# A change to a kernel

A Trainium2 kernel in Tile for eight cores. Each change is traced through the code before it is run; then its result is given, and at the end why.

## The inputs

From the reference program:

~~~python
D_MODEL = 1024
BATCH = 1
SEQ = 256
DEPTH = 1
N_META = 16
CONV_W = D_MODEL // 2
CONV_GROUPS = 8
LRU_W = D_MODEL // 2
LRU_HEADS = 8
D_MIX = CONV_W + LRU_W
D_IN = 2 * CONV_W + 2 * LRU_W
CONV_K = 31
LRU_CONV_K = 4
RG_C = 8.0
N_EXPERTS = 32
TOP_K = 4
D_EXPERT = D_MODEL
SWIGLU_ALPHA = 1.702
SWIGLU_LIMIT = 7.0
NORM_EPS = 1e-6
LN_EPS = 1e-5
kernel_name = "hymba_conformer_rglru_moe_block"
_drawn_inputs = setup_float32
def setup_float32(seed: int = 0) -> dict:
    key = jax.random.key(0)
    ks = jax.random.split(key, 24)
    f32 = jnp.float32
    L = DEPTH
    nrm = lambda k, shape, fan_in: jax.random.normal(k, shape, f32) * (fan_in ** -0.5)
    small = lambda k, shape, s=0.02: jax.random.normal(k, shape, f32) * s
    blk = LRU_W // LRU_HEADS
    u = jax.random.uniform(ks[14], (L, LRU_W), f32, 0.9, 0.999)
    a0 = u ** (1.0 / RG_C)
    lam = jnp.log(a0) - jnp.log1p(-a0)
    return {
        "x": jax.random.normal(ks[0], (BATCH, SEQ, D_MODEL), f32),
        "meta_tokens": jax.random.normal(ks[1], (N_META, D_MODEL), f32),
        "g_mix": 1.0 + small(ks[2], (L, D_MODEL)),
        "w_in": nrm(ks[3], (L, D_MODEL, D_IN), D_MODEL),
        "conv_dw_w": nrm(ks[4], (L, CONV_K, CONV_W), CONV_K),
        "conv_dw_b": small(ks[5], (L, CONV_W)),
        "conv_ln_g": 1.0 + small(ks[6], (L, CONV_W)),
        "conv_ln_b": small(ks[7], (L, CONV_W)),
        "lru_conv_w": nrm(ks[8], (L, LRU_CONV_K, LRU_W), LRU_CONV_K),
        "lru_conv_b": small(ks[9], (L, LRU_W)),
        "lru_wa": nrm(ks[10], (L, LRU_HEADS, blk, blk), blk),
        "lru_ba": small(ks[11], (L, LRU_W)),
        "lru_wx": nrm(ks[12], (L, LRU_HEADS, blk, blk), blk),
        "lru_bx": small(ks[13], (L, LRU_W)),
        "lru_lambda": lam,
        "w_out": nrm(ks[15], (L, D_MIX, D_MODEL), D_MIX),
        "g_ffn": 1.0 + small(ks[16], (L, D_MODEL)),
        "w_router": nrm(ks[17], (L, D_MODEL, N_EXPERTS), D_MODEL),
        "b_router": small(ks[18], (L, N_EXPERTS), 0.01),
        "w_gate_up": nrm(ks[19], (L, N_EXPERTS, D_MODEL, 2 * D_EXPERT), D_MODEL),
        "b_gate_up": small(ks[20], (L, N_EXPERTS, 2 * D_EXPERT)),
        "w_down": nrm(ks[21], (L, N_EXPERTS, D_EXPERT, D_MODEL), D_EXPERT),
        "b_down": small(ks[22], (L, N_EXPERTS, D_MODEL)),
        "g_final": 1.0 + small(ks[23], (D_MODEL,)),
    }
def setup_float32(seed=0):
    import zlib
    import numpy as np
    out = dict(_drawn_inputs(seed))
    spreads = {}
    factors = {'lru_ba': 14.985, 'lru_bx': 10.75, 'b_gate_up': 5.563, 'b_down': 6.398, 'g_final': 8.45}
    for name, (base, spread) in spreads.items():
        noise = np.random.default_rng([zlib.crc32(name.encode()), seed]).standard_normal(out[name].shape)
        drawn = base * np.exp(spread * noise) if base else spread * noise
        out[name] = __import__('jax').numpy.asarray(drawn.astype(out[name].dtype))
    for name, factor in factors.items():
        out[name] = (out[name] * factor).astype(out[name].dtype)
    return out
def setup_inputs():
    return {k: jnp.asarray(v).astype(jnp.bfloat16) for k, v in setup_float32(0).items()}
~~~

## The kernel

This version passes the check below.

~~~python
import concourse.bass as bass
import concourse.tile as tile
from concourse import mybir
A = ("core_a", "core_b", "hbm")
F32 = mybir.dt.float32
BF = mybir.dt.bfloat16
OP = mybir.AluOpType
AF = mybir.ActivationFunctionType
GROUPS = [list(range(8))]
T = 272
NM = 16
C = 64
FALLBACK = True
def input_shard_spec():
    return {
        "conv_dw_w": (None, None, A),
        "conv_dw_b": (None, A),
        "conv_ln_g": (None, A),
        "conv_ln_b": (None, A),
        "lru_conv_w": (None, None, A),
        "lru_conv_b": (None, A),
        "lru_wa": (None, A, None, None),
        "lru_ba": (None, A),
        "lru_wx": (None, A, None, None),
        "lru_bx": (None, A),
        "lru_lambda": (None, A),
        "w_out": (None, None, A),
        "w_router": (None, A, None),
        "w_gate_up": (None, A, None, None),
        "b_gate_up": (None, A, None),
        "w_down": (None, A, None, None),
        "b_down": (None, A, None),
    }
class K:
    pass
def kernel(tc, ins, outs):
    nc = tc.nc
    with (
        tc.sbuf_pool(name="const", bufs=1) as cp,
        tc.sbuf_pool(name="w", bufs=30) as wp,
        tc.psum_pool(name="ps", bufs=8) as pp,
    ):
        body(tc, nc, ins, outs, cp, wp, pp)
def body(tc, nc, ins, outs, cp, wp, pp):
    V, S, G, PE, SP = nc.vector, nc.scalar, nc.gpsimd, nc.tensor, nc.sync
    def sb(name, shape, dt, tag=None):
        return cp.tile(shape, dt, name=name, tag=tag or name)
    def ps(name, shape, dt=F32):
        return pp.tile(shape, dt, name=name, tag="ps")
    pid = SP.partition_id()
    pid_v = V.partition_id()
    warm = sb("warm", [128, 512], BF)
    V.memset(warm[:], 1.0)
    onesf = sb("onesf", [128, 128], F32)
    V.memset(onesf[:], 1.0)
    ones = warm[:, 0:128]
    ident = sb("ident", [128, 128], BF)
    G.affine_select(out=ident[:], in_=ones, pattern=[[-1, 128]], compare_op=OP.is_equal,
                    fill=0.0, base=0, channel_multiplier=1)
    identf = sb("identf", [128, 128], F32)
    G.affine_select(out=identf[:], in_=onesf[:], pattern=[[-1, 128]], compare_op=OP.is_equal,
                    fill=0.0, base=0, channel_multiplier=1)
    ssq = sb("ssq", [128, 3], F32)
    V.memset(ssq[:], 1.0)
    nh = sb("nh", [128, 7], F32)
    V.memset(nh[:, 0:6], -0.5)
    V.memset(nh[:, 6:7], 0.5)
    eps = sb("eps", [128, 1], F32)
    V.memset(eps[:], 1e-6)
    def warmup(n):
        wps = ps("wps", [128, 512])
        for _ in range(n):
            PE.matmul(wps[:], lhsT=ones, rhs=warm[:], start=True, stop=True)
    warmup(7)
    xm = sb("xm", [NM, 1024], BF)
    xt = sb("xt", [128, 2, 1024], BF, "t4a")
    x0 = ins["x"][0]
    for i in range(2):
        SP.dma_start(out=xt[:, i, :], in_=x0[i * 128:(i + 1) * 128, :])
    gro = sb("gro", [16, 128], BF)
    SP.dma_start(out=xm[:], in_=ins["meta_tokens"][:, :])
    SP.dma_start(out=gro[0:8, :], in_=ins["g_mix"][0].rearrange("(k p) -> k p", p=128))
    win = sb("win", [128, 8, 2, 128], BF, "t4b")
    w_in = ins["w_in"][0]
    for half, lo, base in ((0, 0, 0), (1, 0, 512), (0, 64, 1024), (1, 64, 1536)):
        SP.dma_start(
            out=win[:, :, half, lo:lo + 64],
            in_=w_in[:, bass.ds(pid * 64 + base, 64)].rearrange("(k p) c -> p k c", p=128),
        )
    wgu = ins["w_gate_up"][0]
    wdn = ins["w_down"][0]
    wt = {}
    flight = []
    def stream(key, src, shape=(128, 2048), view=None):
        t = wp.tile([128, 2048], BF, name="w", tag="w")
        dst = t[:] if view is None else view(t)
        bi = SP.dma_start(out=dst, in_=src)
        if len(flight) >= 3:
            tc.add_manual_dep(bi.ins, flight[-3].ins.name,
                              mybir.DependencyInfo(mybir.DependencyClass.Sync, mybir.DependencyReason.DATA),
                              reason="bounded weight queue")
        flight.append(bi)
        wt[key] = t
    def gu(e, k):
        stream(("g", e, k), wgu[e, k * 128:(k + 1) * 128, :])
    for k in range(2):
        gu(0, k)
    NR = 42
    vr = sb("vr", [NR, 128], BF)
    idx = {}
    r = 0
    for n in ("conv_dw_b", "conv_ln_g", "conv_ln_b", "lru_conv_b", "lru_ba", "lru_bx", "lru_lambda"):
        idx[n] = r
        G.dma_start(out=vr[r:r + 1, 0:64], in_=ins[n][0:1, :])
        r += 1
    cw = r
    SP.dma_start(out=vr[r:r + 31, 0:64], in_=ins["conv_dw_w"][0])
    lw = r + 31
    SP.dma_start(out=vr[lw:lw + 4, 0:64], in_=ins["lru_conv_w"][0])
    r = lw + 4
    gu(0, 2)
    wax = sb("wax", [128, 2, 64], BF)
    for q, n in enumerate(("lru_wa", "lru_wx")):
        SP.dma_start(out=wax[64:128, q, :], in_=ins[n][0, 0])
    wo = sb("wo", [128, 8, 128], BF)
    for hh in range(2):
        SP.dma_start(
            out=wo[hh * 64:hh * 64 + 64, :, :],
            in_=ins["w_out"][0, hh * 512:(hh + 1) * 512, :].rearrange("(r p) c -> p r c", p=64),
        )
    for k in range(3, 6):
        gu(0, k)
    for e in range(4):
        for k in range(8):
            if (e, k) >= (0, 6):
                gu(e, k)
    for b in range(4):
        for e in range(4):
            src = wdn[e, :, b * 256:(b + 1) * 256].rearrange("(f p) n -> p f n", p=128)
            if (b, e) == (3, 3):
                for h in range(2):
                    stream(("d", e, b, h), src[:, 4 * h:4 * h + 4, :],
                           view=lambda t: t[:, 0:1024].rearrange("p (f n) -> p f n", f=4))
            else:
                stream(("d", e, b), src, view=lambda t: t[:].rearrange("p (f n) -> p f n", f=8))
    gmp = ps("gmp", [128, 8])
    PE.matmul(gmp[:], lhsT=gro[0:8, :], rhs=ident[0:8, 0:8], start=True, stop=True)
    gmf = sb("gmf", [128, 8], F32)
    V.tensor_copy(gmf[:], gmp[:])
    junk = sb("junk", [128, 1024], BF)
    for i in range(2):
        S.activation(junk[:], xt[:, i, :], AF.Square, accum_out=ssq[:, i:i + 1])
    xmj = sb("xmj", [NM, 1024], BF, "dg")
    V.scalar_tensor_tensor(out=xmj[:], in0=xm[:], scalar=1.0, in1=xm[:], op0=OP.mult, op1=OP.mult, accum_out=ssq[0:NM, 2:3])
    rst = sb("rst", [128, 3], F32)
    V.tensor_scalar(out=rst[:], in0=ssq[:], scalar1=1.0 / 1024, scalar2=1e-6, op0=OP.mult, op1=OP.add)
    G.tensor_tensor(out=rst[:], in0=rst[:], in1=nh[:, 0:3], op=OP.pow)
    gmp = ps("gmp", [128, 8])
    PE.matmul(gmp[:], lhsT=gro[0:8, :], rhs=ident[0:8, 0:8], start=True, stop=True)
    gmf = sb("gmf", [128, 8], F32)
    V.tensor_copy(gmf[:], gmp[:])
    junk = sb("junk", [128, 1024], BF)
    for i in range(2):
        S.activation(junk[:], xt[:, i, :], AF.Square, accum_out=ssq[:, i:i + 1])
    xmj = sb("xmj", [NM, 1024], BF, "dg")
    V.scalar_tensor_tensor(out=xmj[:], in0=xm[:], scalar=1.0, in1=xm[:], op0=OP.mult, op1=OP.mult, accum_out=ssq[0:NM, 2:3])
    rst = sb("rst", [128, 3], F32)
    V.tensor_scalar(out=rst[:], in0=ssq[:], scalar1=1.0 / 1024, scalar2=1e-6, op0=OP.mult, op1=OP.add)
    G.tensor_tensor(out=rst[:], in0=rst[:], in1=nh[:, 0:3], op=OP.pow)
    G.dma_start(out=gro[8:16, :], in_=ins["g_ffn"][0].rearrange("(k p) -> k p", p=128))
    wr = sb("wr", [128, 32], BF)
    G.dma_start(out=wr[:], in_=ins["w_router"][0])
    brt = sb("brt", [1, 32], BF)
    G.dma_start(out=brt[:], in_=ins["b_router"][0:1, :])
    bgu = sb("bgu", [8, 4, 256], BF)
    G.dma_start(out=bgu[:], in_=ins["b_gate_up"][0].rearrange("e (t n) -> t e n", t=8))
    bd = sb("bd", [4, 1024], BF)
    G.dma_start(out=bd[:], in_=ins["b_down"][0])
    gfin = sb("gfin", [128, 256], BF)
    gv = ins["g_final"][:].rearrange("(b n) -> b n", b=4)
    for b in range(4):
        G.dma_start(out=gfin[b * 32:(b + 1) * 32, :], in_=gv[b:b + 1, :].to_broadcast([32, 256]))
    trif = sb("trif", [128, 128], F32, "tf")
    G.affine_select(out=trif[:], in_=onesf[:], pattern=[[1, 128]], compare_op=OP.is_gt,
                    fill=0.0, base=0, channel_multiplier=-1)
    tri = sb("tri", [128, 128], BF)
    G.tensor_copy(tri[:], trif[:])
    blk = sb("blk", [128, 128], F32)
    id32 = sb("id32", [128, 32], F32)
    G.tensor_copy(id32[0:32, :], identf[0:32, 0:32])
    for u in range(1, 4):
        G.tensor_copy(id32[u * 32:u * 32 + 32, :], identf[u * 32:u * 32 + 32, u * 32:u * 32 + 32])
    G.tensor_copy(blk[:].rearrange("p (u v) -> p u v", u=4), id32[:].unsqueeze(1).to_broadcast([128, 4, 32]))
    d8f = sb("d8f", [8, 8, C], F32, "tf")
    G.memset(d8f[:], 1.0)
    G.affine_select(out=d8f[:], in_=d8f[:], pattern=[[-1, 8], [0, C]], compare_op=OP.is_equal,
                    fill=0.0, base=0, channel_multiplier=1)
    d8 = sb("d8", [8, 8 * C], BF)
    G.tensor_copy(d8[:], d8f[:].rearrange("p a b -> p (a b)"))
    iot = sb("iot", [128, C], BF)
    G.iota(iot[:], pattern=[[1, C]], base=0, channel_multiplier=0, allow_small_or_imprecise_dtypes=True)
    zw = sb("zw", [128, 256], BF)
    G.memset(zw[:], 0.0)
    zf = sb("zf", [128, 16], F32)
    V.tensor_reduce(out=zf[:], in_=identf[:].rearrange("p (u v) -> p v u", v=16), axis=mybir.AxisListType.X, op=OP.add)
    V.tensor_copy(zw[:, 128:144], zf[:])
    e0 = sb("e0", [128, 8], F32)
    G.memset(e0[:], 0.0)
    G.memset(e0[:, 0:1], 1.0)
    xhl = sb("xhl", [128, 2, 8, T], BF, "t8")
    xh, xl = xhl[:, 0, :, :], xhl[:, 1, :, :]
    pz = [ps("pz0", [128, T]), ps("pz1", [128, T])]
    def zstep(k):
        for q, xx in enumerate((xh, xl)):
            for h in (1, 0):
                PE.matmul(pz[h][:], lhsT=win[:, k, h, :], rhs=xx[:, k, :], start=(k == 0 and q == 0), stop=(k == 7 and q == 1))
    for k in range(8):
        tp = ps("tp", [128, T], BF)
        PE.transpose(tp[:, 0:NM], xm[:, k * 128:(k + 1) * 128], ident[0:NM, 0:NM])
        for i in range(2):
            PE.transpose(tp[:, NM + i * 128:NM + (i + 1) * 128], xt[:, i, k * 128:(k + 1) * 128], ident[:])
        S.activation(xh[:, k, :], tp[:], AF.Copy, scale=gmf[:, k:k + 1])
        V.scalar_tensor_tensor(out=xl[:, k, :], in0=tp[:], scalar=gmf[:, k:k + 1], in1=xh[:, k, :],
                               op0=OP.mult, op1=OP.subtract)
        if k >= 3:
            zstep(k - 3)
    V.tensor_copy(vr[:, 64:128], vr[:, 0:64])
    pvp = ps("pvp", [128, NR])
    NRR = r
    PE.matmul(pvp[:, 0:NRR], lhsT=vr[0:NRR, :], rhs=ident[0:NRR, 0:NRR], start=True, stop=True)
    pv = sb("pv", [128, NR], F32)
    V.tensor_copy(pv[:, 0:NRR], pvp[:, 0:NRR])
    def col(n, lo, hi):
        return pv[lo:hi, idx[n]:idx[n] + 1]
    identh = sb("identh", [128, 64], F32)
    V.tensor_scalar(out=identh[0:64, :], in0=identf[0:64, 0:64], scalar1=0.5, scalar2=None, op0=OP.mult)
    V.tensor_scalar(out=identh[64:128, :], in0=identf[64:128, 64:128], scalar1=0.5, scalar2=None, op0=OP.mult)
    dg = sb("dg", [128, 31, 64], BF)
    G.tensor_tensor(
        out=dg[:],
        in0=identh[:].unsqueeze(1).to_broadcast([128, 31, 64]),
        in1=pv[:, cw:cw + 31].unsqueeze(2).to_broadcast([128, 31, 64]),
        op=OP.mult,
    )
    H = slice(64, 128)
    sm = sb("sm", [128, 16], F32)
    lam = col("lru_lambda", 64, 128)
    S.activation(sm[H, 0:1], lam, AF.Abs)
    S.activation(sm[H, 1:2], sm[H, 0:1], AF.Exp, scale=-1.0)
    G.tensor_scalar(out=sm[H, 2:3], in0=sm[H, 1:2], scalar1=1.0, scalar2=None, op0=OP.add)
    S.activation(sm[H, 3:4], sm[H, 2:3], AF.Ln)
    G.tensor_scalar(out=sm[H, 4:5], in0=sm[H, 2:3], scalar1=1.0, scalar2=None, op0=OP.subtract)
    G.tensor_scalar(out=sm[H, 5:6], in0=sm[H, 4:5], scalar1=1e-30, scalar2=None, op0=OP.max)
    V.reciprocal(sm[H, 5:6], sm[H, 5:6])
    G.tensor_tensor(out=sm[H, 5:6], in0=sm[H, 5:6], in1=sm[H, 1:2], op=OP.mult)
    G.tensor_tensor(out=sm[H, 5:6], in0=sm[H, 5:6], in1=sm[H, 3:4], op=OP.mult)
    G.tensor_scalar(out=sm[H, 6:7], in0=sm[H, 4:5], scalar1=0.0, scalar2=None, op0=OP.is_equal)
    G.tensor_tensor(out=sm[H, 6:7], in0=sm[H, 6:7], in1=sm[H, 1:2], op=OP.mult)
    G.tensor_tensor(out=sm[H, 5:6], in0=sm[H, 5:6], in1=sm[H, 6:7], op=OP.add)
    G.tensor_scalar(out=sm[H, 7:8], in0=lam, scalar1=-1.0, scalar2=0.0, op0=OP.mult, op1=OP.max)
    G.tensor_tensor(out=sm[H, 5:6], in0=sm[H, 5:6], in1=sm[H, 7:8], op=OP.add)
    G.tensor_scalar(out=sm[H, 8:9], in0=sm[H, 5:6], scalar1=-4.0, scalar2=None, op0=OP.mult)
    G.tensor_scalar(out=sm[H, 9:10], in0=sm[H, 5:6], scalar1=4.0, scalar2=None, op0=OP.mult)
    G.tensor_scalar(out=sm[H, 10:11], in0=col("lru_ba", 64, 128), scalar1=0.5, scalar2=None, op0=OP.mult)
    G.tensor_scalar(out=sm[H, 11:12], in0=col("lru_bx", 64, 128), scalar1=0.5, scalar2=None, op0=OP.mult)
    Lo = slice(0, 64)
    G.tensor_scalar(out=sm[Lo, 12:13], in0=col("conv_ln_g", 0, 64), scalar1=0.5, scalar2=None, op0=OP.mult)
    G.tensor_scalar(out=sm[Lo, 13:14], in0=col("conv_ln_b", 0, 64), scalar1=0.5, scalar2=None, op0=OP.mult)
    rbp = ps("rbp", [128, T])
    dr = sb("dr", [128, 3, 128], F32)
    for i in range(3):
        n = 128 if i < 2 else NM
        V.tensor_scalar(out=dr[0:n, i, 0:n], in0=identf[0:n, 0:n], scalar1=rst[0:n, i:i + 1], scalar2=None, op0=OP.mult)
        dst = rbp[:, NM + i * 128:NM + (i + 1) * 128] if i < 2 else rbp[:, 0:NM]
        PE.matmul(dst, lhsT=onesf[0:n, :], rhs=dr[0:n, i, 0:n], start=True, stop=True)
    rb = sb("rb", [128, T], F32)
    V.tensor_copy(rb[:], rbp[:])
    for k in range(5, 8):
        zstep(k)
    za = sb("za", [128, 3 + T], F32)
    G.memset(za[:, 0:3], 0.0)
    zb = sb("zb", [128, T], F32)
    V.tensor_tensor(out=zb[:], in0=pz[1][:], in1=rb[:], op=OP.mult)
    V.tensor_tensor(out=za[:, 3:], in0=pz[0][:], in1=rb[:], op=OP.mult)
    th = sb("th", [64, T], F32)
    S.activation(th[:], zb[Lo, :], AF.Tanh, scale=0.5)
    uc = sb("uc", [64, T], F32)
    V.scalar_tensor_tensor(out=uc[:], in0=th[:], scalar=1.0, in1=za[Lo, 3:], op0=OP.add, op1=OP.mult)
    uhl = sb("uhl", [128, 14 + T], BF)
    G.memset(uhl[:, 0:14], 0.0)
    V.tensor_copy(uhl[Lo, 14:], uc[:])
    V.tensor_tensor(out=uhl[H, 14:], in0=uc[:], in1=uhl[Lo, 14:], op=OP.subtract)
    cv = [ps("cv0", [128, 64]), ps("cv1", [128, 64])]
    for i in range(2):
        PE.matmul(cv[i][:], lhsT=ones[0:1, :], rhs=vr[0:1, 0:64], start=True, stop=False)
        for j in range(31):
            PE.matmul(cv[i][:], lhsT=uhl[:, 128 * i + j:128 * i + j + 128], rhs=dg[:, j, :], start=False, stop=(j == 30))
    st = sb("st", [128, 2, 6], F32)
    for i in range(2):
        V.bn_stats(st[:, i, :], cv[i][:])
    sta = sb("sta", [128, 8, 12], F32)
    with tc.collective(replica_groups=GROUPS, shared_outs=[sta[:]], sems=1) as cc:
        inc = cc.remote_dma_broadcast_einops(sta[:], st[:].rearrange("p a b -> p (a b)"), remote_sem=cc.sems[0], repeat="R p f -> S p R f")
        cc.wait_inc(cc.sems[0], inc, acquire=[sta[:]])
    is0 = sb("is0", [128, 1], F32)
    V.tensor_copy(is0[:], e0[:, bass.ds(pid_v, 1)])
    gfp = ps("gfp", [128, 16])
    PE.matmul(gfp[:], lhsT=gro[:], rhs=ident[0:16, 0:16], start=True, stop=True)
    gff = sb("gff", [128, 8], F32)
    V.tensor_copy(gff[:], gfp[:, 8:16])
    V.tensor_copy(sm[:, 14:15], gff[:, bass.ds(pid_v, 1)])
    wrg = sb("wrg", [128, 32], F32)
    V.tensor_scalar(out=wrg[:], in0=wr[:], scalar1=sm[:, 14:15], scalar2=None, op0=OP.mult)
    bdb = sb("bdb", [128, 2, 1024], BF)
    for pr in range(2):
        for b in range(2):
            bp = ps("bp", [128, 512])
            PE.matmul(bp[:], lhsT=d8[0:4, pr * 128:(pr + 1) * 128], rhs=bd[:, b * 512:(b + 1) * 512], start=True, stop=True)
            S.activation(bdb[:, pr, b * 512:(b + 1) * 512], bp[:], AF.Copy)
    brp = ps("brp", [128, 32])
    PE.matmul(brp[:], lhsT=ones[0:1, :], rhs=brt[:], start=True, stop=True)
    brb = sb("brb", [128, 32], F32)
    V.tensor_copy(brb[:], brp[:])
    xs = sb("xs", [128, 2, 128], BF)
    V.tensor_copy(xs[:], xt[:, :, bass.ds(pid_v * 128, 128)])
    g1 = sb("g1", [128, T], F32)
    S.activation(g1[H, :], zb[H, :], AF.Square)
    V.tensor_scalar(out=g1[H, :], in0=g1[H, :], scalar1=0.044715, scalar2=1.0, op0=OP.mult, op1=OP.add)
    V.tensor_tensor(out=g1[H, :], in0=g1[H, :], in1=zb[H, :], op=OP.mult)
    S.activation(g1[H, :], g1[H, :], AF.Tanh, scale=0.7978845608028654)
    V.scalar_tensor_tensor(out=g1[H, :], in0=g1[H, :], scalar=1.0, in1=zb[H, :], op0=OP.add, op1=OP.mult)
    lf = sb("lf", [128, T], F32)
    V.tensor_scalar(out=lf[H, :], in0=za[H, 0:T], scalar1=pv[H, lw:lw + 1], scalar2=col("lru_conv_b", 64, 128), op0=OP.mult, op1=OP.add)
    for j in range(1, 4):
        V.scalar_tensor_tensor(out=lf[H, :], in0=za[H, j:j + T], scalar=pv[H, lw + j:lw + j + 1], in1=lf[H, :], op0=OP.mult, op1=OP.add)
    lhl = sb("lhl", [128, 2, T], BF)
    V.tensor_copy(lhl[H, 0, :], lf[H, :])
    V.tensor_tensor(out=lhl[H, 1, :], in0=lf[H, :], in1=lhl[H, 0, :], op=OP.subtract)
    pg = [ps("pg0", [128, T]), ps("pg1", [128, T])]
    for q in range(2):
        for v in range(2):
            PE.matmul(pg[q][H, :], lhsT=wax[H, q, :], rhs=lhl[H, v, :], start=(v == 0), stop=(v == 1))
    tr_ = sb("tr_", [128, T], F32, "th")
    ti_ = sb("ti_", [128, T], F32, "uc")
    S.activation(tr_[H, :], pg[0][H, :], AF.Tanh, scale=0.5, bias=sm[H, 10:11])
    S.activation(ti_[H, :], pg[1][H, :], AF.Tanh, scale=0.5, bias=sm[H, 11:12])
    aa = sb("aa", [128, T], F32, "rb")
    S.activation(aa[H, :], tr_[H, :], AF.Exp, scale=sm[H, 8:9], bias=sm[H, 8:9])
    tl = sb("tl", [128, T], F32)
    S.activation(tl[H, :], tr_[H, :], AF.Tanh, scale=sm[H, 9:10], bias=sm[H, 9:10])
    a2 = sb("a2", [128, T], F32)
    V.tensor_tensor(out=a2[H, :], in0=aa[H, :], in1=aa[H, :], op=OP.mult)
    V.scalar_tensor_tensor(out=a2[H, :], in0=a2[H, :], scalar=1.0, in1=tl[H, :], op0=OP.add, op1=OP.mult)
    S.activation(a2[H, :], a2[H, :], AF.Sqrt)
    G.memset(a2[H, 0:1], 1.0)
    V.scalar_tensor_tensor(out=ti_[H, :], in0=ti_[H, :], scalar=1.0, in1=lf[H, :], op0=OP.add, op1=OP.mult)
    V.tensor_tensor(out=ti_[H, :], in0=ti_[H, :], in1=a2[H, :], op=OP.mult)
    hs = sb("hs", [128, T], F32, "za")
    V.tensor_tensor_scan(hs[H, :], aa[H, :], ti_[H, :], initial=0.0, op0=OP.mult, op1=OP.add)
    mix = sb("mix", [128, 2, 256], BF)
    V.scalar_tensor_tensor(out=hs[H, NM:], in0=hs[H, NM:], scalar=0.25, in1=g1[H, NM:], op0=OP.mult, op1=OP.mult)
    V.tensor_copy(mix[H, 0, :], hs[H, NM:])
    V.tensor_tensor(out=mix[H, 1, :], in0=hs[H, NM:], in1=mix[H, 0, :], op=OP.subtract)
    mv = sb("mv", [128, 2, 2], F32)
    lr = sb("lr", [128, 2], F32)
    for i in range(2):
        V.bn_aggr(mv[:, i, :], sta[:, :, i * 6:(i + 1) * 6])
    V.tensor_scalar(out=lr[:], in0=mv[:, :, 1], scalar1=1e-5, scalar2=None, op0=OP.add)
    G.tensor_tensor(out=lr[:], in0=lr[:], in1=nh[:, 0:2], op=OP.pow)
    xn = sb("xn", [128, 2, 64], F32)
    xnp = ps("xnp", [64, 256])
    for i in range(2):
        V.tensor_scalar(out=xn[:, i, :], in0=cv[i][:], scalar1=mv[:, i, 0:1], scalar2=lr[:, i:i + 1], op0=OP.subtract, op1=OP.mult)
        PE.transpose(xnp[:, i * 128:(i + 1) * 128], xn[:, i, :], identf[:])
    st_ = sb("st_", [64, 256], F32)
    sv_ = sb("sv_", [64, 256], F32)
    S.activation(st_[:], xnp[:], AF.Tanh, scale=sm[Lo, 12:13], bias=sm[Lo, 13:14])
    V.tensor_scalar(out=sv_[:], in0=xnp[:], scalar1=sm[Lo, 12:13], scalar2=sm[Lo, 13:14], op0=OP.mult, op1=OP.add)
    V.scalar_tensor_tensor(out=sv_[:], in0=st_[:], scalar=1.0, in1=sv_[:], op0=OP.add, op1=OP.mult)
    V.tensor_copy(mix[Lo, 0, :], sv_[:])
    V.tensor_tensor(out=mix[Lo, 1, :], in0=sv_[:], in1=mix[Lo, 0, :], op=OP.subtract)
    ev = sb("ev", [128, 8, 512], BF, "t8")
    with tc.collective(replica_groups=GROUPS, shared_outs=[ev[:]], sems=1) as cc:
        inc = cc.remote_dma_broadcast_einops(ev[:], mix[:].rearrange("p a b -> p (a b)"), remote_sem=cc.sems[0], repeat="R p f -> S p R f")
        cc.wait_inc(cc.sems[0], inc, acquire=[ev[:]])
    warmup(11)
    hTp = ps("hTp", [128, 256])
    for i in range(2):
        PE.matmul(hTp[:, i * 128:(i + 1) * 128], lhsT=xs[:, i, :], rhs=ident[:], start=(i == 0), stop=False, skip_group_check=True)
    for r in range(8):
        for q in range(2):
            PE.matmul(hTp[:], lhsT=wo[:, r, :], rhs=ev[:, r, q * 256:(q + 1) * 256], start=False, stop=(r == 7 and q == 1), skip_group_check=True)
    hT = sb("hT", [128, 2, 128], F32)
    hTv = hTp[:].rearrange("p (S i a) -> p i S a", i=2, a=16)
    S.activation(hT[:, 0, :].rearrange("p (S a) -> p S a", a=16), hTv[:, 0], AF.Copy)
    V.tensor_copy(hT[:, 1, :].rearrange("p (S a) -> p S a", a=16), hTv[:, 1])
    pk = sb("pk", [128, 66], F32)
    hb = sb("hb", [128, 256], BF)
    lgp = ps("lgp", [128, 64])
    for i in range(2):
        hp = ps("hp", [128, 128])
        PE.transpose(hp[:], hT[:, i, :], identf[:])
        S.activation(junk[:, 0:128], hp[:], AF.Square, accum_out=pk[:, 64 + i:65 + i])
        V.tensor_copy(hb[:, i * 128:(i + 1) * 128], hp[:])
    for i in range(2):
        PE.matmul(lgp[:, i * 32:(i + 1) * 32], lhsT=hT[:, i, :], rhs=wrg[:], start=True, stop=True)
    V.tensor_copy(pk[:, 0:64], lgp[:])
    epk = sb("epk", [128, 8, 66], F32, "xm")
    hall = sb("hall", [128, 8, 256], BF, "t4b")
    with tc.collective(replica_groups=GROUPS, shared_outs=[epk[:], hall[:]], sems=2) as cc:
        inc0 = cc.remote_dma_broadcast_einops(epk[:], pk[:], remote_sem=cc.sems[0], repeat="R p f -> S p R f")
        inc1 = cc.remote_dma_broadcast_einops(hall[:], hb[:], remote_sem=cc.sems[1], repeat="R p f -> S p R f")
        cc.wait_inc(cc.sems[0], inc0, acquire=[epk[:]])
        lgs = sb("lgs", [128, 2], F32)
        V.tensor_reduce(out=lgs[:], in_=epk[:, :, 64:66].rearrange("p r f -> p f r"), axis=mybir.AxisListType.X, op=OP.add)
        rr = sb("rr", [128, 2], F32)
        V.tensor_scalar(out=rr[:], in0=lgs[:], scalar1=1.0 / 1024, scalar2=1e-6, op0=OP.mult, op1=OP.add)
        G.tensor_tensor(out=rr[:], in0=rr[:], in1=nh[:, 0:2], op=OP.pow)
        cc.wait_inc(cc.sems[1], inc1, acquire=[hall[:]])
    lg = sb("lg", [128, 64], F32)
    V.tensor_reduce(out=lg[:], in_=epk[:, :, 0:64].rearrange("p r f -> p f r"), axis=mybir.AxisListType.X, op=OP.add)
    m8 = sb("m8", [128, 2, 8], F32)
    rm = sb("rm", [128, 2, 32], F32)
    ex = sb("ex", [128, 2, 32], F32)
    gt = sb("gt", [128, 2, 32], F32)
    gs = sb("gs", [128, 2], F32)
    nm = sb("nm", [128, 2], F32)
    for i in range(2):
        L = lg[:, i * 32:(i + 1) * 32]
        V.scalar_tensor_tensor(out=L, in0=L, scalar=rr[:, i:i + 1], in1=brb[:], op0=OP.mult, op1=OP.add)
        V.max(m8[:, i, :], L)
        V.tensor_scalar(out=nm[:, i:i + 1], in0=m8[:, i, 0:1], scalar1=-1.0, scalar2=None, op0=OP.mult)
        S.activation(ex[:, i, :], L, AF.Exp, bias=nm[:, i:i + 1])
        V.memset(m8[:, i, 4:8], 3.0e38)
        V.match_replace(out=rm[:, i, :], in_to_replace=m8[:, i, :], in_values=L, imm_value=-3.0e38)
        V.tensor_tensor(out=rm[:, i, :], in0=rm[:, i, :], in1=L, op=OP.not_equal)
        V.tensor_tensor(out=ex[:, i, :], in0=ex[:, i, :], in1=rm[:, i, :], op=OP.mult)
        V.tensor_reduce(out=gs[:, i:i + 1], in_=ex[:, i, :], axis=mybir.AxisListType.X, op=OP.add)
    V.reciprocal(gs[:], gs[:])
    msk = sb("msk", [128, 2, 4], BF)
    gat = sb("gat", [128, 2, 4], F32)
    for i in range(2):
        V.tensor_copy(msk[:, i, :], rm[:, i, bass.ds(pid_v * 4, 4)])
        V.tensor_scalar(out=gat[:, i, :], in0=ex[:, i, bass.ds(pid_v * 4, 4)], scalar1=gs[:, i:i + 1], scalar2=None, op0=OP.mult)
    posp = ps("posp", [128, 8])
    PE.matmul(posp[:, 0:4], lhsT=tri[:], rhs=msk[:, 0, :], start=True, stop=True, skip_group_check=True)
    PE.matmul(posp[:, 4:8], lhsT=ones[:], rhs=msk[:, 0, :], start=True, stop=False, skip_group_check=True)
    PE.matmul(posp[:, 4:8], lhsT=tri[:], rhs=msk[:, 1, :], start=False, stop=True, skip_group_check=True)
    pos = sb("pos", [128, 8], BF)
    posf = sb("posf", [128, 8], F32)
    V.tensor_scalar(out=posf[:], in0=msk[:].rearrange("p a b -> p (a b)"), scalar1=-1000.0, scalar2=1000.0, op0=OP.mult, op1=OP.add)
    V.tensor_tensor(out=pos[:], in0=posf[:], in1=posp[:], op=OP.add)
    eq = sb("eq", [128, 2, 4 * C], BF)
    sel = sb("sel", [128, 2, 4 * C], BF)
    sg = sb("sg", [128, 2, 4 * C], BF)
    for i in range(2):
        V.tensor_tensor(out=eq[:, i, :].rearrange("p (e s) -> p e s", e=4), in0=iot[:].unsqueeze(1).to_broadcast([128, 4, C]),
                        in1=pos[:, i * 4:i * 4 + 4].unsqueeze(2).to_broadcast([128, 4, C]), op=OP.is_equal)
        V.tensor_scalar(out=sel[:, i, :], in0=eq[:, i, :], scalar1=rr[:, i:i + 1], scalar2=None, op0=OP.mult)
    xg = sb("xg", [128, 8, 4 * C], BF, "t4a")
    for k in range(8):
        gp = ps("gp", [128, 4 * C])
        for i in range(2):
            PE.matmul(gp[:], lhsT=hall[:, k, i * 128:(i + 1) * 128], rhs=sel[:, i, :], start=(i == 0), stop=(i == 1))
        if k % 2:
            S.activation(xg[:, k, :], gp[:], AF.Copy, scale=gff[:, k:k + 1])
        else:
            V.tensor_scalar(out=xg[:, k, :], in0=gp[:], scalar1=gff[:, k:k + 1], scalar2=None, op0=OP.mult)
    gat_b = sb("gat_b", [128, 2, 4], BF)
    V.tensor_copy(gat_b[:], gat[:])
    for i in range(2):
        G.tensor_tensor(out=sg[:, i, :].rearrange("p (e s) -> p e s", e=4), in0=eq[:, i, :].rearrange("p (e s) -> p e s", e=4),
                        in1=gat_b[:, i, :].unsqueeze(2).to_broadcast([128, 4, C]), op=OP.mult)
    sgT = sb("sgT", [128, 2, 256], BF)
    for pr in range(2):
        for i in range(2):
            tp2 = ps("tp2", [128, 128], BF)
            PE.transpose(tp2[:], sg[:, i, pr * 128:(pr + 1) * 128], ident[:])
            S.activation(sgT[:, pr, i * 128:(i + 1) * 128], tp2[:], AF.Copy)
    hbase = sb("hbase", [128, 8, 256], BF, "t8")
    G.tensor_scalar(out=hbase[:], in0=hall[:], scalar1=is0[:], scalar2=None, op0=OP.mult)
    act = [sb(f"act{e}", [128, 8 * C], BF) for e in range(4)]
    for e in range(4):
        pgl = [ps("pgl", [128, 8 * C]), ps("pln", [128, 8 * C])]
        for q in range(2):
            PE.matmul(pgl[q][:], lhsT=bgu[:, e, :].rearrange("t (f two) -> t f two", two=2)[:, :, q], rhs=d8[:], start=True, stop=False, skip_group_check=True)
        for k in range(8):
            w = wt["g", e, k][:].rearrange("p (t f two) -> p t f two", t=8, two=2)
            for q in range(2):
                for t in range(8):
                    PE.matmul(pgl[q][:, t * C:(t + 1) * C], lhsT=w[:, t, :, q], rhs=xg[:, k, e * C:(e + 1) * C],
                              start=False, stop=(k == 7), skip_group_check=True)
        gg = cp.tile([128, 8 * C], BF, name="gg", tag="gg", bufs=2)
        ll = cp.tile([128, 8 * C], BF, name="ll", tag="ll", bufs=2)
        tt = cp.tile([128, 8 * C], BF, name="tt", tag="tt", bufs=2)
        V.tensor_scalar(out=gg[:], in0=pgl[0][:], scalar1=7.0, scalar2=0.5, op0=OP.min, op1=OP.mult)
        S.activation(tt[:], gg[:], AF.Tanh, scale=1.702)
        V.tensor_scalar(out=ll[:], in0=pgl[1][:], scalar1=7.0, scalar2=-7.0, op0=OP.min, op1=OP.max)
        V.scalar_tensor_tensor(out=gg[:], in0=ll[:], scalar=1.0, in1=gg[:], op0=OP.add, op1=OP.mult)
        V.scalar_tensor_tensor(out=act[e][:], in0=tt[:], scalar=1.0, in1=gg[:], op0=OP.add, op1=OP.mult)
    S.activation(sm[:, 15:16], act[3][:, 0:1], AF.Abs)
    S.activation(sm[:, 15:16], sm[:, 15:16], AF.Sqrt)
    NB = 4
    W = 1024 // NB
    rcv = sb("rcv", [128, NB, 2, W], BF, "dg")
    fin = sb("fin", [128, 8, W], BF, "t4a")
    ob = sb("ob", [128, W], BF)
    with tc.collective(replica_groups=GROUPS, shared_outs=[rcv[:], fin[:]], sems=NB + 1) as cc:
        for b in range(NB):
            yb = cp.tile([128, 2, W], BF, name="yb", tag="yb", bufs=NB)
            y = [ps("y0", [128, W]), ps("y1", [128, W])]
            last = b == NB - 1
            hres = [hbase[:, 2 * b:2 * b + 2, i * 128:(i + 1) * 128] for i in range(2)]
            if last:
                for i in range(2):
                    PE.matmul(y[i][:], lhsT=ident[:], rhs=hres[i], start=True, stop=False)
            for pr in range(2):
                dp = ps("dp", [128, W])
                order = [(f, u) for u in range(2) for f in range(8)] if last and pr == 1 else [(f, u) for f in range(8) for u in range(2)]
                for f, u in order:
                    e = 2 * pr + u
                    if ("d", e, b) in wt:
                        w = wt["d", e, b][:, f * W:(f + 1) * W]
                    else:
                        w = wt["d", e, b, f // 4][:, (f % 4) * W:(f % 4 + 1) * W]
                    PE.matmul(dp[u * 64:u * 64 + 64, :], lhsT=act[e][:, f * C:(f + 1) * C], rhs=w, start=(f == 0), stop=(f == 7))
                od = cp.tile([128, W], BF, name="od", tag="od", bufs=2)
                V.tensor_tensor(out=od[:], in0=dp[:], in1=bdb[:, pr, b * W:(b + 1) * W], op=OP.add)
                for i in range(2):
                    PE.matmul(y[i][:], lhsT=sgT[:, pr, i * 128:(i + 1) * 128], rhs=od[:], start=(pr == 0 and not last), stop=(pr == 1))
            if last:
                V.tensor_copy(yb[:, 0, :], y[0][:])
                S.activation(yb[:, 1, :], y[1][:], AF.Copy)
            else:
                for i in range(2):
                    V.tensor_tensor(out=yb[:, i, :].rearrange("p (u c) -> p u c", u=2), in0=y[i][:].rearrange("p (u c) -> p u c", u=2), in1=hres[i], op=OP.add)
            inc = cc.remote_dma_broadcast_einops(rcv[:, b], yb[:], remote_sem=cc.sems[b], rearrange="R (S a) i n -> S (R a) i n", sizes={"a": 16})
            cc.wait_inc(cc.sems[b], inc, acquire=[rcv[:, b]])
        yr = ps("yr", [128, W])
        for b in range(NB):
            for i in range(2):
                o = 128 - (b * 32 + i * 16)
                PE.matmul(yr[:], lhsT=zw[:, o:o + 128], rhs=rcv[:, b, i, :], start=(b == 0 and i == 0), stop=(b == NB - 1 and i == 1))
        fs = sb("fs", [128, 1], F32)
        S.activation(junk[:, 0:W], yr[:], AF.Square, accum_out=fs[:])
        fp = ps("fp", [128, 1])
        PE.matmul(fp[:], lhsT=blk[:], rhs=fs[:], start=True, stop=True)
        fr = sb("fr", [128, 1], F32)
        S.activation(fr[:], fp[:], AF.Sqrt, scale=1.0 / 1024, bias=eps[:])
        V.reciprocal(fr[:], fr[:])
        V.scalar_tensor_tensor(out=ob[:], in0=yr[:], scalar=fr[:], in1=gfin[:], op0=OP.mult, op1=OP.mult)
        inc = cc.remote_dma_broadcast_einops(fin[:], ob[:], remote_sem=cc.sems[NB], repeat="R p f -> S p R f")
        cc.wait_inc(cc.sems[NB], inc, acquire=[fin[:]])
    o = outs[0][0].rearrange("(S q) (b n) -> b q S n", S=8, b=NB)
    for b in range(NB):
        (SP if b % 2 else S).dma_start(out=o[b], in_=fin[b * 32:(b + 1) * 32, :, :])
~~~

## The check

Each version is built for the chip and then run in the instruction-level simulator with its race detector on. The run must end, and the outputs must be finite and agree with the reference within bounds. A version can fail by a data race, a semaphore race, a deadlock, NaN or inf, wrong values, a read of memory that it has not written, or a refusal by the build. The simulator fills memory that was never written with NaN and refuses most reads of bytes that still belong to an earlier tile. Tile gives a tile its slot at its first write; tiles of one tag take their slots in the order in which the code first writes them, while other ready work may be reordered; a deadlock over slots is found when the kernel is built. The race detector takes semaphore waits and drains, with what follows from them, as order. Queue order serves between TensorE's matmuls and transposes, except in the row-tile case below; on another engine it does not order a compute instruction's write after an earlier compute instruction's read, whatever the distance. It also counts as data races, when nothing orders them, two engines on one PSUM bank and 32-partition quadrant, reads included; two matmuls from different row tiles of one tiling mode into one bank and quadrant; and two Pool instructions in which different Q7 cores both read or both write the same 16 partitions, the cores being counted from each operand's start partition. A wait on an engine's compute instruction covers its earlier compute instructions. Most reads of SBUF or PSUM bytes last written under another tensor's name are refused, padding included.

## Change 1, to the kernel above

~~~diff
--- before.py
+++ after.py
@@ -50,7 +50,8 @@
     pid = SP.partition_id()
     pid_v = V.partition_id()
     warm = sb("warm", [128, 512], BF)
-    V.memset(warm[:], 1.0)
+    V.memset(warm[:, 0:128], 1.0)
+    V.memset(warm[:, 128:512], 1.0)
     onesf = sb("onesf", [128, 128], F32)
     V.memset(onesf[:], 1.0)
     ones = warm[:, 0:128]
@@ -67,11 +68,16 @@
     V.memset(nh[:, 6:7], 0.5)
     eps = sb("eps", [128, 1], F32)
     V.memset(eps[:], 1e-6)
+    sm = sb("sm", [128, 18], F32)
+    V.memset(sm[:, 16:17], 0.0)
+    S.activation(sm[:, 17:18], sm[:, 16:17], AF.Tanh)
     def warmup(n):
         wps = ps("wps", [128, 512])
         for _ in range(n):
             PE.matmul(wps[:], lhsT=ones, rhs=warm[:], start=True, stop=True)
-    warmup(7)
+    lamb = sb("lamb", [128, 1], BF)
+    G.dma_start(out=lamb[64:128, :], in_=ins["lru_lambda"][0:1, :].rearrange("a c -> c a"))
+    warmup(6)
     xm = sb("xm", [NM, 1024], BF)
     xt = sb("xt", [128, 2, 1024], BF, "t4a")
     x0 = ins["x"][0]
@@ -103,13 +109,11 @@
         wt[key] = t
     def gu(e, k):
         stream(("g", e, k), wgu[e, k * 128:(k + 1) * 128, :])
-    for k in range(2):
-        gu(0, k)
-    NR = 42
+    NR = 41
     vr = sb("vr", [NR, 128], BF)
     idx = {}
     r = 0
-    for n in ("conv_dw_b", "conv_ln_g", "conv_ln_b", "lru_conv_b", "lru_ba", "lru_bx", "lru_lambda"):
+    for n in ("conv_dw_b", "conv_ln_g", "conv_ln_b", "lru_conv_b", "lru_ba", "lru_bx"):
         idx[n] = r
         G.dma_start(out=vr[r:r + 1, 0:64], in_=ins[n][0:1, :])
         r += 1
@@ -118,7 +122,8 @@
     lw = r + 31
     SP.dma_start(out=vr[lw:lw + 4, 0:64], in_=ins["lru_conv_w"][0])
     r = lw + 4
-    gu(0, 2)
+    for k in range(3):
+        gu(0, k)
     wax = sb("wax", [128, 2, 64], BF)
     for q, n in enumerate(("lru_wa", "lru_wx")):
         SP.dma_start(out=wax[64:128, q, :], in_=ins[n][0, 0])
@@ -147,23 +152,30 @@
     PE.matmul(gmp[:], lhsT=gro[0:8, :], rhs=ident[0:8, 0:8], start=True, stop=True)
     gmf = sb("gmf", [128, 8], F32)
     V.tensor_copy(gmf[:], gmp[:])
+    H = slice(64, 128)
+    lam = sm[H, 16:17]
+    V.tensor_copy(lam, lamb[H, :])
+    S.activation(sm[H, 0:1], lam, AF.Abs)
+    S.activation(sm[H, 1:2], sm[H, 0:1], AF.Exp, scale=-1.0)
+    G.tensor_scalar(out=sm[H, 2:3], in0=sm[H, 1:2], scalar1=1.0, scalar2=None, op0=OP.add)
+    S.activation(sm[H, 3:4], sm[H, 2:3], AF.Ln)
+    G.tensor_scalar(out=sm[H, 4:5], in0=sm[H, 2:3], scalar1=1.0, scalar2=None, op0=OP.subtract)
+    G.tensor_scalar(out=sm[H, 5:6], in0=sm[H, 4:5], scalar1=1e-30, scalar2=None, op0=OP.max)
+    V.reciprocal(sm[H, 5:6], sm[H, 5:6])
+    G.tensor_tensor(out=sm[H, 5:6], in0=sm[H, 5:6], in1=sm[H, 1:2], op=OP.mult)
+    G.tensor_tensor(out=sm[H, 5:6], in0=sm[H, 5:6], in1=sm[H, 3:4], op=OP.mult)
+    G.tensor_scalar(out=sm[H, 6:7], in0=sm[H, 4:5], scalar1=0.0, scalar2=None, op0=OP.is_equal)
+    G.tensor_tensor(out=sm[H, 6:7], in0=sm[H, 6:7], in1=sm[H, 1:2], op=OP.mult)
+    G.tensor_tensor(out=sm[H, 5:6], in0=sm[H, 5:6], in1=sm[H, 6:7], op=OP.add)
+    G.tensor_scalar(out=sm[H, 7:8], in0=lam, scalar1=-1.0, scalar2=0.0, op0=OP.mult, op1=OP.max)
+    G.tensor_tensor(out=sm[H, 5:6], in0=sm[H, 5:6], in1=sm[H, 7:8], op=OP.add)
+    G.tensor_scalar(out=sm[H, 8:9], in0=sm[H, 5:6], scalar1=-4.0, scalar2=None, op0=OP.mult)
+    G.tensor_scalar(out=sm[H, 9:10], in0=sm[H, 5:6], scalar1=4.0, scalar2=None, op0=OP.mult)
     junk = sb("junk", [128, 1024], BF)
-    for i in range(2):
-        S.activation(junk[:], xt[:, i, :], AF.Square, accum_out=ssq[:, i:i + 1])
-    xmj = sb("xmj", [NM, 1024], BF, "dg")
-    V.scalar_tensor_tensor(out=xmj[:], in0=xm[:], scalar=1.0, in1=xm[:], op0=OP.mult, op1=OP.mult, accum_out=ssq[0:NM, 2:3])
-    rst = sb("rst", [128, 3], F32)
-    V.tensor_scalar(out=rst[:], in0=ssq[:], scalar1=1.0 / 1024, scalar2=1e-6, op0=OP.mult, op1=OP.add)
-    G.tensor_tensor(out=rst[:], in0=rst[:], in1=nh[:, 0:3], op=OP.pow)
-    gmp = ps("gmp", [128, 8])
-    PE.matmul(gmp[:], lhsT=gro[0:8, :], rhs=ident[0:8, 0:8], start=True, stop=True)
-    gmf = sb("gmf", [128, 8], F32)
-    V.tensor_copy(gmf[:], gmp[:])
-    junk = sb("junk", [128, 1024], BF)
-    for i in range(2):
-        S.activation(junk[:], xt[:, i, :], AF.Square, accum_out=ssq[:, i:i + 1])
-    xmj = sb("xmj", [NM, 1024], BF, "dg")
-    V.scalar_tensor_tensor(out=xmj[:], in0=xm[:], scalar=1.0, in1=xm[:], op0=OP.mult, op1=OP.mult, accum_out=ssq[0:NM, 2:3])
+    xmj = sb("xmj", [128, 1024], BF, "dg")
+    V.scalar_tensor_tensor(out=xmj[:], in0=xt[:, 0, :], scalar=1.0, in1=xt[:, 0, :], op0=OP.mult, op1=OP.mult, accum_out=ssq[:, 0:1])
+    S.activation(junk[:], xt[:, 1, :], AF.Square, accum_out=ssq[:, 1:2])
+    V.scalar_tensor_tensor(out=xmj[0:NM, :], in0=xm[:], scalar=1.0, in1=xm[:], op0=OP.mult, op1=OP.mult, accum_out=ssq[0:NM, 2:3])
     rst = sb("rst", [128, 3], F32)
     V.tensor_scalar(out=rst[:], in0=ssq[:], scalar1=1.0 / 1024, scalar2=1e-6, op0=OP.mult, op1=OP.add)
     G.tensor_tensor(out=rst[:], in0=rst[:], in1=nh[:, 0:3], op=OP.pow)
@@ -242,25 +254,6 @@
         in1=pv[:, cw:cw + 31].unsqueeze(2).to_broadcast([128, 31, 64]),
         op=OP.mult,
     )
-    H = slice(64, 128)
-    sm = sb("sm", [128, 16], F32)
-    lam = col("lru_lambda", 64, 128)
-    S.activation(sm[H, 0:1], lam, AF.Abs)
-    S.activation(sm[H, 1:2], sm[H, 0:1], AF.Exp, scale=-1.0)
-    G.tensor_scalar(out=sm[H, 2:3], in0=sm[H, 1:2], scalar1=1.0, scalar2=None, op0=OP.add)
-    S.activation(sm[H, 3:4], sm[H, 2:3], AF.Ln)
-    G.tensor_scalar(out=sm[H, 4:5], in0=sm[H, 2:3], scalar1=1.0, scalar2=None, op0=OP.subtract)
-    G.tensor_scalar(out=sm[H, 5:6], in0=sm[H, 4:5], scalar1=1e-30, scalar2=None, op0=OP.max)
-    V.reciprocal(sm[H, 5:6], sm[H, 5:6])
-    G.tensor_tensor(out=sm[H, 5:6], in0=sm[H, 5:6], in1=sm[H, 1:2], op=OP.mult)
-    G.tensor_tensor(out=sm[H, 5:6], in0=sm[H, 5:6], in1=sm[H, 3:4], op=OP.mult)
-    G.tensor_scalar(out=sm[H, 6:7], in0=sm[H, 4:5], scalar1=0.0, scalar2=None, op0=OP.is_equal)
-    G.tensor_tensor(out=sm[H, 6:7], in0=sm[H, 6:7], in1=sm[H, 1:2], op=OP.mult)
-    G.tensor_tensor(out=sm[H, 5:6], in0=sm[H, 5:6], in1=sm[H, 6:7], op=OP.add)
-    G.tensor_scalar(out=sm[H, 7:8], in0=lam, scalar1=-1.0, scalar2=0.0, op0=OP.mult, op1=OP.max)
-    G.tensor_tensor(out=sm[H, 5:6], in0=sm[H, 5:6], in1=sm[H, 7:8], op=OP.add)
-    G.tensor_scalar(out=sm[H, 8:9], in0=sm[H, 5:6], scalar1=-4.0, scalar2=None, op0=OP.mult)
-    G.tensor_scalar(out=sm[H, 9:10], in0=sm[H, 5:6], scalar1=4.0, scalar2=None, op0=OP.mult)
     G.tensor_scalar(out=sm[H, 10:11], in0=col("lru_ba", 64, 128), scalar1=0.5, scalar2=None, op0=OP.mult)
     G.tensor_scalar(out=sm[H, 11:12], in0=col("lru_bx", 64, 128), scalar1=0.5, scalar2=None, op0=OP.mult)
     Lo = slice(0, 64)
@@ -302,27 +295,6 @@
     with tc.collective(replica_groups=GROUPS, shared_outs=[sta[:]], sems=1) as cc:
         inc = cc.remote_dma_broadcast_einops(sta[:], st[:].rearrange("p a b -> p (a b)"), remote_sem=cc.sems[0], repeat="R p f -> S p R f")
         cc.wait_inc(cc.sems[0], inc, acquire=[sta[:]])
-    is0 = sb("is0", [128, 1], F32)
-    V.tensor_copy(is0[:], e0[:, bass.ds(pid_v, 1)])
-    gfp = ps("gfp", [128, 16])
-    PE.matmul(gfp[:], lhsT=gro[:], rhs=ident[0:16, 0:16], start=True, stop=True)
-    gff = sb("gff", [128, 8], F32)
-    V.tensor_copy(gff[:], gfp[:, 8:16])
-    V.tensor_copy(sm[:, 14:15], gff[:, bass.ds(pid_v, 1)])
-    wrg = sb("wrg", [128, 32], F32)
-    V.tensor_scalar(out=wrg[:], in0=wr[:], scalar1=sm[:, 14:15], scalar2=None, op0=OP.mult)
-    bdb = sb("bdb", [128, 2, 1024], BF)
-    for pr in range(2):
-        for b in range(2):
-            bp = ps("bp", [128, 512])
-            PE.matmul(bp[:], lhsT=d8[0:4, pr * 128:(pr + 1) * 128], rhs=bd[:, b * 512:(b + 1) * 512], start=True, stop=True)
-            S.activation(bdb[:, pr, b * 512:(b + 1) * 512], bp[:], AF.Copy)
-    brp = ps("brp", [128, 32])
-    PE.matmul(brp[:], lhsT=ones[0:1, :], rhs=brt[:], start=True, stop=True)
-    brb = sb("brb", [128, 32], F32)
-    V.tensor_copy(brb[:], brp[:])
-    xs = sb("xs", [128, 2, 128], BF)
-    V.tensor_copy(xs[:], xt[:, :, bass.ds(pid_v * 128, 128)])
     g1 = sb("g1", [128, T], F32)
     S.activation(g1[H, :], zb[H, :], AF.Square)
     V.tensor_scalar(out=g1[H, :], in0=g1[H, :], scalar1=0.044715, scalar2=1.0, op0=OP.mult, op1=OP.add)
@@ -353,14 +325,6 @@
     V.scalar_tensor_tensor(out=a2[H, :], in0=a2[H, :], scalar=1.0, in1=tl[H, :], op0=OP.add, op1=OP.mult)
     S.activation(a2[H, :], a2[H, :], AF.Sqrt)
     G.memset(a2[H, 0:1], 1.0)
-    V.scalar_tensor_tensor(out=ti_[H, :], in0=ti_[H, :], scalar=1.0, in1=lf[H, :], op0=OP.add, op1=OP.mult)
-    V.tensor_tensor(out=ti_[H, :], in0=ti_[H, :], in1=a2[H, :], op=OP.mult)
-    hs = sb("hs", [128, T], F32, "za")
-    V.tensor_tensor_scan(hs[H, :], aa[H, :], ti_[H, :], initial=0.0, op0=OP.mult, op1=OP.add)
-    mix = sb("mix", [128, 2, 256], BF)
-    V.scalar_tensor_tensor(out=hs[H, NM:], in0=hs[H, NM:], scalar=0.25, in1=g1[H, NM:], op0=OP.mult, op1=OP.mult)
-    V.tensor_copy(mix[H, 0, :], hs[H, NM:])
-    V.tensor_tensor(out=mix[H, 1, :], in0=hs[H, NM:], in1=mix[H, 0, :], op=OP.subtract)
     mv = sb("mv", [128, 2, 2], F32)
     lr = sb("lr", [128, 2], F32)
     for i in range(2):
@@ -372,6 +336,7 @@
     for i in range(2):
         V.tensor_scalar(out=xn[:, i, :], in0=cv[i][:], scalar1=mv[:, i, 0:1], scalar2=lr[:, i:i + 1], op0=OP.subtract, op1=OP.mult)
         PE.transpose(xnp[:, i * 128:(i + 1) * 128], xn[:, i, :], identf[:])
+    mix = sb("mix", [128, 2, 256], BF)
     st_ = sb("st_", [64, 256], F32)
     sv_ = sb("sv_", [64, 256], F32)
     S.activation(st_[:], xnp[:], AF.Tanh, scale=sm[Lo, 12:13], bias=sm[Lo, 13:14])
@@ -379,10 +344,38 @@
     V.scalar_tensor_tensor(out=sv_[:], in0=st_[:], scalar=1.0, in1=sv_[:], op0=OP.add, op1=OP.mult)
     V.tensor_copy(mix[Lo, 0, :], sv_[:])
     V.tensor_tensor(out=mix[Lo, 1, :], in0=sv_[:], in1=mix[Lo, 0, :], op=OP.subtract)
+    V.scalar_tensor_tensor(out=ti_[H, :], in0=ti_[H, :], scalar=1.0, in1=lf[H, :], op0=OP.add, op1=OP.mult)
+    V.tensor_tensor(out=ti_[H, :], in0=ti_[H, :], in1=a2[H, :], op=OP.mult)
+    hs = sb("hs", [128, T], F32, "za")
+    V.tensor_tensor_scan(hs[H, :], aa[H, :], ti_[H, :], initial=0.0, op0=OP.mult, op1=OP.add)
+    V.scalar_tensor_tensor(out=hs[H, NM:], in0=hs[H, NM:], scalar=0.25, in1=g1[H, NM:], op0=OP.mult, op1=OP.mult)
+    V.tensor_copy(mix[H, 0, :], hs[H, NM:])
+    V.tensor_tensor(out=mix[H, 1, :], in0=hs[H, NM:], in1=mix[H, 0, :], op=OP.subtract)
     ev = sb("ev", [128, 8, 512], BF, "t8")
     with tc.collective(replica_groups=GROUPS, shared_outs=[ev[:]], sems=1) as cc:
         inc = cc.remote_dma_broadcast_einops(ev[:], mix[:].rearrange("p a b -> p (a b)"), remote_sem=cc.sems[0], repeat="R p f -> S p R f")
         cc.wait_inc(cc.sems[0], inc, acquire=[ev[:]])
+    is0 = sb("is0", [128, 1], F32)
+    V.tensor_copy(is0[:], e0[:, bass.ds(pid_v, 1)])
+    gfp = ps("gfp", [128, 16])
+    PE.matmul(gfp[:], lhsT=gro[:], rhs=ident[0:16, 0:16], start=True, stop=True)
+    gff = sb("gff", [128, 8], F32)
+    V.tensor_copy(gff[:], gfp[:, 8:16])
+    V.tensor_copy(sm[:, 14:15], gff[:, bass.ds(pid_v, 1)])
+    wrg = sb("wrg", [128, 32], F32)
+    V.tensor_scalar(out=wrg[:], in0=wr[:], scalar1=sm[:, 14:15], scalar2=None, op0=OP.mult)
+    bdb = sb("bdb", [128, 2, 1024], BF)
+    for pr in range(2):
+        for b in range(2):
+            bp = ps("bp", [128, 512])
+            PE.matmul(bp[:], lhsT=d8[0:4, pr * 128:(pr + 1) * 128], rhs=bd[:, b * 512:(b + 1) * 512], start=True, stop=True)
+            S.activation(bdb[:, pr, b * 512:(b + 1) * 512], bp[:], AF.Copy)
+    brp = ps("brp", [128, 32])
+    PE.matmul(brp[:], lhsT=ones[0:1, :], rhs=brt[:], start=True, stop=True)
+    brb = sb("brb", [128, 32], F32)
+    V.tensor_copy(brb[:], brp[:])
+    xs = sb("xs", [128, 2, 128], BF)
+    V.tensor_copy(xs[:], xt[:, :, bass.ds(pid_v * 128, 128)])
     warmup(11)
     hTp = ps("hTp", [128, 256])
     for i in range(2):
~~~

### Trace

1. The hunks, in order.
 - `warm`: one memset becomes two, columns 0:128 and 128:512.
 - `sm` is allocated early as [128, 18]. Column 16 is memset, and a Tanh writes column 17.
 - New tile `lamb` [128, 1] BF, with a Pool-queue DMA into rows 64:128. `warmup(7)` becomes `warmup(6)`.
 - `NR` goes from 42 to 41 and `lru_lambda` leaves `vr`. `gu(0, 0..2)` now follows the conv loads.
 - The lambda chain moves to just after `gmf`, and `lam = sm[H, 16:17]`. The duplicate sum-of-squares and `gmp` blocks go. `xmj` becomes [128, 1024] in tag "dg".
 - The old chain and the old `sm` allocation go.
 - The block from `is0` to `xs` moves from after the `sta` collective to after the `ev` collective (PSUM tag "ps": `gfp`, four `bp`, `brp`).
 - The LRU tail (`ti_`, `hs`, `mix[H]`) moves below `mix[Lo]`.

2. `warm`. The two memsets cover [0,128) and [128,512), so all 512 columns are written. `ident` reads `ones = warm[:, 0:128]`, written by the first; the warm-up matmul reads all 512. One fewer warm-up matmul changes only `wps`, which nothing reads. Closed.

3. The `lamb` DMA. The spec splits `lru_lambda` on its last axis eight ways, so each core holds [1, 64]. `rearrange("a c -> c a")` gives [64, 1], and `lamb[64:128, :]` is [64, 1], so shapes and dtype agree (BF to BF, no cast). The destination takes its partitions from dim 0, as the Trainium skill's SBUF page requires. Could this source be refused? It becomes 64 runs of two bytes. The skill's DMA page describes a non-contiguous last dimension as one descriptor per element, which is slow but runs, and 64 descriptors is small. Here the last dimension has count 1, with nothing to step. A builder check on such a pattern is not visible in the printed lines; a small doubt remains.

4. `lam`. `V.tensor_copy(lam, lamb[H, :])` reads only rows 64:128, the rows the DMA wrote; rows 0:64 of `lamb` are never read. The copy widens bf16 to fp32. Before, the value went through a matmul with the identity into fp32, which is the same number. Both operands start at partition 64. The write to `sm[H, 16:17]` follows a V memset of column 16 and a ScalarE read of it by the Tanh. That is a write after a read across engines on one tile, which Tile tracks and orders with a semaphore. Column 17 is written and never read.

5. The lambda chain, column by column.
 - 0 from `lam`, 1 from 0, 2 from 1, 3 from 2, 4 from 2, 5 from 4. Then `V.reciprocal` on 5, then 5 with 1 and 3. 6 comes from 4 and 1, 7 from `lam`, 8 and 9 from 5.
 - Every read column is written before it, and `H` is defined just above. `col` is defined later, and the moved chain no longer calls it.
 - Columns 10 to 13 are still written at the old place, from `pv`, on the same tile `sm`. The second `sm = sb(...)` is deleted, so no fresh tile hides columns 8 and 9 from the later `aa` and `tl` activations.

6. Pool cores on `sm`. Could two Pool instructions touch the same partitions of `sm` with different cores? Every Pool operand of the chain starts at 64, so partitions 64:80 always fall to the same core. The `sm[Lo, 12:14]` writes start at 0 and touch other partitions. Pool neither reads nor writes `lamb` except by DMA. No Pool operand is in PSUM. Closed for `sm`.

7. `vr`. Six names fill rows 0..5. Then `cw = 6`, conv rows 6..36, `lw = 37`, rows 37..40, and `r = 41`. `NR = 41` matches, and the copy `vr[:, 64:128] <- vr[:, 0:64]` reads 41 rows, all written. `NRR = 41` is within `ident[0:41, 0:41]` and `pv` has 41 columns. The last index used is `lw + 3 = 40`. `vr[0:1, 0:64]` is still `conv_dw_b`. Closed.

8. Weight stream. The keys now run gu(0,0), (0,1), (0,2), then 3..5, then the rest: the same sequence of "w" tiles. `flight[-3]` is always an earlier DMA, so the bound forms no cycle. The first expert still finds all of `wt["g", 0, 0..7]`.

9. Sums of squares. `ssq` starts as 1.0. V writes column 0 from `xt[:, 0, :]`, ScalarE writes column 1 from `xt[:, 1, :]`, and V writes rows 0:16 of column 2. Does the V accumulator overwrite or add? The old code ran the meta form twice over one column; an adding form would have left 1 + 2·ssq there, and the meta tokens would have entered the conv and the scan scaled wrongly. Column 0 uses the same instruction form, so it holds the sum of squares. Accumulation is into fp32. `gmp` and `gmf` survive in one copy, above the chain.

10. `xmj` rows 0:16 are written twice by V, a write after a write on one tile, tracked by Tile; nobody reads them. Tag "dg" holds `xmj` 2048 bytes, `dg` 31·64·2 = 3968, `rcv` 4·2·256·2 = 4096, so the slot is unchanged. `dg` is written whole before its matmuls.

11. Space. The "w" pool is 30·4096 = 122880 bytes. The const tiles add to about 84900 bytes by their largest tag users, plus about 800 for small tiles at 32 bytes each, in all near 208600 against about 208 KiB (about 212,800). The slack is about 4.2 KB. `lamb` and two more `sm` columns add well under 200 bytes, and the old kernel fits. Closed.

12. PSUM order of tag "ps", eight slots: `cv0`, `cv1`, `pg0`, `pg1`, `xnp`, then `gfp`, `bp`×4, `brp`, `wps`, `hTp`. Could a first write wait on a later one?
 - `pg0` and `pg1` end at the two Tanh reads.
 - `cv0` and `cv1` end at the `xn` subtraction.
 - `xnp` ends at `st_` and `sv_`.
 - With all five held, three slots remain for `gfp` and `bp`, each drained by one V or ScalarE instruction that needs no later tile. The chain cannot close. Each reuse waits for the prior reader, so no bank is shared by two live tiles.

13. Moved setup block. `xs` reads `xt` (tag "t4a"); the next tile of that tag, `xg`, is first written after the router in code order, so the read comes earlier. `gfp` reads all 16 rows of `gro`, filled by the SP and Pool DMAs. `gff`, `wrg`, `brb`, `bdb`, `is0` and `xs` are all made before `hTp`, `lgp`, `lg`, `xg`, `hbase` and `od` use them. `sm[:, 14:15]` is written before `wrg` reads it.

14. LRU tail. `ti_`, `lf`, `a2`, `aa` and `g1` are alive with tags "uc", "rb" and their own; no later tile takes those tags. `hs` takes the slot of `za` after the `lf` reads. `mix` is now allocated before `mix[Lo]`, and both halves of both columns are written before the broadcast. `ev` takes "t8" from `xhl`, last read in `zstep(7)`. The collective is still entered in the same order on each core.

15. Weighing. No step yields a certain fault. The riskiest new access is the two-byte-per-partition load of `lamb` and its read through `sm[H, 16:17]`. It is closed by `V.tensor_copy(lam, lamb[H, :])` reading exactly rows 64:128. The remaining doubt is a builder objection to that load. The forecast is that the version passes.

Verdict before the run: it passes the check (chance of passing: 83 in 100).

### Result

The version passed the check.

## Why change 1 passed

A near version read memory that it had not written, or went out of bounds:

~~~text
concourse.bass_interp.WorkerFailure: Worker process crashed during simulation: 1 (exit code 1), 2 (exit code 1), 3 (exit code 1), 4 (exit code 1), 5 (exit code 1), 6 (exit code 1), 7 (exit code 1), 8 (exit code 1)
Worker 1 raised RuntimeError: Attempt to read data for sbuf tensor vr_147 (id: 19) accessed memory that's partially uninitialized
(The other workers' errors are in this exception's `raised`, and on stderr.)
~~~

From that version to this one:

~~~diff
--- before.py
+++ after.py
@@ -110,5 +110,5 @@
     def gu(e, k):
         stream(("g", e, k), wgu[e, k * 128:(k + 1) * 128, :])
-    NR = 42
+    NR = 41
     vr = sb("vr", [NR, 128], BF)
     idx = {}
~~~

The easiest place to break is the row count of `vr`. Removing "lru_lambda" leaves six names in rows 0 to 5. `cw = 6` puts the 31 conv rows in 6 to 36, and `lw = 37` puts four rows in 37 to 40. So 41 rows are filled.

The copy `V.tensor_copy(vr[:, 64:128], vr[:, 0:64])` does not use `r`; it reads every row that `vr` was allocated with. `NR = 41` makes that exactly the rows written.

The near version differs only by `NR = 42`. Row 41 then exists, no DMA fills it, and the copy reads it. The message names the tensor, `vr_147`, as "partially uninitialized". It does not name the instruction, but the copy is the only reader of `vr` that reaches row 41: the matmul into `pvp` takes only `vr[0:NRR, :]` with `NRR = r`, which is 41, and the ones into `cv[i]` take only `vr[0:1, 0:64]`.

The original kernel had the same copy and `NR = 42`. The lambda row protected it there: 7 + 31 + 4 = 42.

The deciding rule, from the check and the message, is that a copy must not read SBUF memory never written. Lambda itself now comes through `lamb`, written and read on rows 64:128 only.

On a chip. No chip run of this version is shown, and a pass in the simulator leaves that open.

The trace in hindsight. The forecast was right. Step 7 decided it: 6 + 31 + 4 = 41 rows, matching `NR = 41`, with the full-height copy named as the reader. Step 15 called the `lamb` load the riskiest access instead; the near run shows that the row count was the place that broke, and step 7 had already closed it.

The pass settles the doubt left open in steps 3 and 15: the build accepts the `lamb` load. It also bears out the space and slot arguments of steps 11 and 12. Step 9 inferred from the earlier kernel's behaviour that the accumulator output overwrites; the pass agrees, without showing it directly.

To carry over. When a packed tile loses a row, recount the rows written against its allocated height, and look for an instruction that takes the whole height by `[:, ...]` while others are bounded by the running count.
